# A change to a kernel

A Trainium2 kernel in raw Bass. Each change is traced through the code before it is run; then its result is given, and at the end why.

## The inputs

From the reference program:

~~~python
D_MODEL = 1024
BATCH = 1
SEQ = 512
DEPTH = 1
D_PLE = 256
HEAD_DIM = 64
ROPE_DIM = HEAD_DIM // 4
ROPE_THETA = 500000.0
N_HEADS_A = 8
N_HEADS_B = 8
WIDTH_A = N_HEADS_A * HEAD_DIM
WIDTH_B = N_HEADS_B * HEAD_DIM
N_IDX_HEADS = 8
IDX_DIM = 64
TOPK_MAX = 256
Q_BLOCK = 128
EPS = 1e-6
NEG = -1e30
SPLITS = (WIDTH_A, HEAD_DIM, HEAD_DIM, WIDTH_A,
          N_IDX_HEADS * IDX_DIM, IDX_DIM, N_IDX_HEADS,
          WIDTH_B, WIDTH_B, WIDTH_B, N_HEADS_B, WIDTH_B)
D_IN = sum(SPLITS)
ROPE_THETA_2 = 10000.0
BLOCK = 128
SWA_HEADS = 8
SWA_KV_HEADS = 2
SWA_GROUP = SWA_HEADS // SWA_KV_HEADS
WINDOW = 128
MLA_HEADS = 8
MLA_NOPE_DIM = 64
MLA_ROPE_DIM = 32
MLA_V_DIM = 64
MLA_QK_DIM = MLA_NOPE_DIM + MLA_ROPE_DIM
Q_LORA_RANK = 384
KV_LORA_RANK = 256
D_FF = -(-8 * D_MODEL // (3 * 256)) * 256
IN_WIDTH = int(sum(IN_SIZES))
IN_OFFSETS = [int(v) for v in np.cumsum(IN_SIZES)[:-1]]
_drawn_inputs = setup_inputs
def setup_inputs(seed=0):
    out = dict(first_inputs(seed))
    for name, value in second_inputs(seed + 1).items():
        if name != "x":
            out[name + "_2"] = value
    return out
def setup_inputs(seed=0):
    import zlib
    import numpy as np
    out = dict(_drawn_inputs(seed))
    spreads = {}
    factors = {'g_post': 4.427,
     'g_ple': 4.707,
     'mix_norm_g_2': 8.0,
     'swa_sinks_2': 182.463,
     'q_norm_g_2': 8.0,
     'kv_norm_g_2': 8.0,
     'ffn_norm_g_2': 5.708,
     'final_norm_g_2': 23.931}
    for name, (base, spread) in spreads.items():
        noise = np.random.default_rng([zlib.crc32(name.encode()), seed]).standard_normal(out[name].shape)
        drawn = base * np.exp(spread * noise) if base else spread * noise
        out[name] = __import__('jax').numpy.asarray(drawn.astype(out[name].dtype))
    for name, factor in factors.items():
        out[name] = (out[name] * factor).astype(out[name].dtype)
    return out
~~~

## The kernel

This version passes the check below. Parts that the changes do not touch are left out, as marked.

~~~python
from contextlib import ExitStack
import numpy as np
import concourse.bass as bass
from concourse import mybir
F32 = mybir.dt.float32
F32R = mybir.dt.float32r
BF16 = mybir.dt.bfloat16
ALU = mybir.AluOpType
ACT = mybir.ActivationFunctionType
P = 128
S = 512
NB = S // P
D = 1024
KD = D // P
DH = 64
H = 8
# ... lines 17 to 62 left out
    for n, half, freqs in (
        ("1", 8, f(500000.0) ** (-np.arange(8, dtype=f) / f(8))),
        ("2", 32, f(10000.0) ** (-np.arange(0, 64, 2, dtype=f) / f(64))),
        ("3", 16, f(10000.0) ** (-np.arange(0, 32, 2, dtype=f) / f(32))),
    ):
# ... lines 68 to 71 left out
def halves_apart():
    head, half, f = np.meshgrid(np.arange(H), np.arange(2), np.arange(DH // 2), indexing="ij")
    at = S // 2 * (head // 4) + P * half + DH // 2 * (head % 4) + f
# ... lines 75 to 82 left out
def plan_weights():
# ... lines 84 to 103 left out
    unit("ga", D, 4, [(w1, O_GA, WA)])
    unit("qa", D, 4, [(w1, O_QA, WA)])
    unit("gb", D, 4, [(w1, O_GB, WA)])
# ... lines 107 to 116 left out
    unit("sq", D, 4, [("w_swa_q", 0, 512)])
    unit("skv", D, 8, [(w2, O2_KV, 256)])
# ... lines 119 to 125 left out
    unit("ukv", KVR, 2, [("w_ukv_2", DH, DH)], H)
# ... lines 127 to 132 left out
        unit(f"wp{i}", D, 4, [("w_out_2", 512 * i, 512)])
    for i in range(DFF // 256):
        unit(f"f{i}", D, 4, [("w_gate_2", 256 * i, 256), ("w_up_2", 256 * i, 256)])
# ... lines 136 to 142 stand in the diff
        self.name, self.index = name, index
        self.units = [(h, b) for h in range(H) for b in range(NB)]
        self.keys = keys
# ... lines 146 to 152 left out
ATT = {n: Attn(n, i, k) for i, (n, k) in enumerate((("fox", causal_keys), ("dsa", causal_keys),
                                                    ("swa", band_keys), ("mla", causal_keys)))}
NU = NB * H
SIDE = {"fox": ("ga", "qa"), "dsa": ("m0", "m1"), "swa": ("n0", "n1"), "mla": ("n2", "n3")}
# ... lines 157 to 231 left out
def build(nc, dram, out):
    ctx = ExitStack()
    with ctx:
        def sb(name, shape, dt=F32):
            return ctx.enter_context(nc.sbuf_tensor(name, shape, dt))
        def sem(name):
            return ctx.enter_context(nc.semaphore(name))
        def place(name, offset, shape, dt=F32):
            with ExitStack() as st:
                if offset:
                    st.enter_context(nc.sbuf_tensor("below_" + name, [P, int(offset * 256)], F32))
                return st.enter_context(nc.sbuf_tensor(name, shape, dt))
# ... lines 244 to 267 left out
        sq = sb("sq", [P, 2, S])
# ... lines 269 to 296 left out
        sgM = [place(f"sgM{i}", at, [P, NB, S]) for i, at in enumerate((123, 0, 8, 92))]
# ... lines 298 to 303 left out
        yA, yB = place("yA", 72, [P, KD, S]), place("yB", 88, [P, KD, S])
        zH, zL = place("zH", 115, [P, NB, S], F32R), [place(f"zL{i}", at, [P, 2, S], F32R) for i, at in enumerate((16, 36))]
        z_hi1 = [t[:, j, :] for t in (zH, uH) for j in range(NB)]
# ... lines 307 to 313 stand in the diff
        kd2 = place("kd2", 60, [P, 2, 2, NB, P], F32R)
        skS = place("skS", 68, [P, 2, 2, S], F32R)
        vsS = place("vsS", 76, [P, 2, NB, 2, DH], F32R)
# ... lines 317 to 332 left out
        gates2 = ([sgN0[:, j, :] for j in range(NB)] + [sgN1[:, j, :] for j in range(NB)]
                  + [sq[:, 0, :], sq[:, 1, :], ssum[:], sgN2[:]] + [sgN3[:, j, :] for j in range(NB)])
# ... lines 335 to 352 left out
        w_landed = [sem(f"w_landed{i}") for i in range(2)]
        w_hi_ready, w_lo_ready, w_used = sem("w_hi_ready"), sem("w_lo_ready"), sem("w_used")
# ... lines 355 to 362 left out
        roped = sem("roped")
# ... lines 364 to 372 left out
        split_hi, split_lo, v_lo_ready = sem("split_hi"), sem("split_lo"), sem("v_lo_ready")
# ... lines 374 to 380 left out
        x_new, y_ready = sem("x_new"), sem("y_ready")
# ... lines 382 to 386 left out
        fin_bias, fin_inv = sem("fin_bias"), sem("fin_inv")
        half_scaled = [sem(f"half_scaled{i}") for i in range(2)]
        dve_step, act_step = sem("dve_step"), sem("act_step")
# ... lines 390 to 396 stand in the diff
            return ((tQ, tK), (oddQ, oddK))[j % 2][part][:, :].bitcast(F32R)
        def pair_lo(part, j):
            return (qbT, kbT)[part][:, j, :].bitcast(F32R)
# ... lines 400 to 412 left out
        def wait_used(eng, c):
            if c in LAST_OF:
                wait_filled(eng, LAST_OF[c], len(USE[LAST_OF[c]]) - 1)
            else:
                eng.wait_ge(w_used, sum(1 for i in range(c + 1) if i not in LAST_OF))
# ... lines 418 to 424 left out
        def p_views(a, i, pt, part):
            h, b = a.units[i]
            at = [p_place(a, h, kb, b) for kb in p_order(a, h, b)]
            step = at[1] - at[0] if len(at) > 1 else 1
            return pt[:, part, at[0]:at[-1] + 1:step, :]
        def t_view(a, i):
# ... lines 431 to 436 stand in the diff
            steps_ready, chunks_ready = ((qi_hi, w_hi_ready), (qi_lo, w_lo_ready))[part_]
            if k % 4 == 3:
                eng.wait_ge(chunks_ready, k // 4 + 1)
            else:
                eng.wait_ge(steps_ready, 3 * (k // 4) + k % 4 + 1)
        def qi_done(ins, part_, k):
            steps_ready, chunks_ready = ((qi_hi, w_hi_ready), (qi_lo, w_lo_ready))[part_]
# ... lines 444 to 449 left out
        landed, total = [], [0, 0]
        for c, (per, _, ps, _) in enumerate(CHUNKS):
            total[c % 2] += sum(16 * (per if heads > 1 else 1) for _, _, _, _, _, heads in ps) if c >= 2 else 0
            landed.append(total[c % 2])
        block = ctx.enter_context(nc.Block())
        @block.sync
        def _(sp_):
            sp_.dma_start(gv[:], dram["gains"]).then_inc(gains_landed, 16)
            xv = dram["xT"].rearrange("(k p) t -> p k t", p=P)
            def load(c):
                if c >= 2:
                    sp_.wait_ge(w_hi_ready, c - 1)
                    sp_.wait_ge(w_lo_ready, c - 1)
                per, n, ps, _ = CHUNKS[c]
                v = w_view(w_raw, c)
                for arr, r0, c0, w, off, heads in ps:
                    if heads > 1:
                        for k in range(per):
                            rows = dram[arr][0, r0 + k * P:r0 + (k + 1) * P, :].rearrange("p (h d) -> p h d", h=heads)
                            sp_.dma_start(v[:, k, :].rearrange("p (h d) -> p h d", h=heads),
                                          rows[:, :, c0:c0 + w]).then_inc(w_landed[c % 2], 16)
                        continue
                    src = dram[arr][0, r0:r0 + per * P, c0:c0 + w].rearrange("(k p) n -> p k n", p=P)
                    sp_.dma_start(v[:, :, off:off + w], src).then_inc(w_landed[c % 2], 16)
            def load_cum(h):
                sp_.dma_start(cB[:, h % 2, :], cum_dram[h:h + 1, :].broadcast_to([P, S])).then_inc(cum_landed[h % 2], 16)
            def stack_head(h):
                sp_.wait_ge(pair_hi_ready, 2 * (h // 2) + 2)
                sp_.wait_ge(pair_lo_ready, 2 * (h // 2) + 2)
                r = slice(DH * (h % 2), DH * (h % 2) + DH)
                hi, lo = ([f(p, h // 2)[r, :] for p in range(2)] for f in (pair_hi, pair_lo))
                for dst, top, bottom in ((fQ[:, h % 2, :], hi[0], lo[0]), (fK[:, h % 2, 0, :], hi[1], hi[1]),
                                         (fK[:, h % 2, 1, :], lo[1], lo[1])):
                    sp_.dma_start(dst[0:DH].bitcast(F32), top.bitcast(F32)).then_inc(head_landed[h % 2], 16)
                    sp_.dma_start(dst[DH:P].bitcast(F32), bottom.bitcast(F32)).then_inc(head_landed[h % 2], 16)
            arr, _, c0, w, _, _ = CHUNKS[0][2][0]
            for i in range(len(X_PIECES)):
                a, b = X_PIECES[i]
                sp_.dma_start(xT[:, a:b, :], xv[:, a:b, :]).then_inc(x_landed[i], 16)
                a, b = W_PIECES[i]
                src = dram[arr][0, a * P:b * P, c0:c0 + w].rearrange("(k p) n -> p k n", p=P)
                dst = w_raw[:, a // 4, 512 * (a % 4):512 * (a % 4) + 512 * (b - a)]
# ... lines 492 to 509 stand in the diff
                    sp_.dma_start(cst[:], dram["cst"][:, P:]).then_inc(cst_landed, 16)
                if c == UNITS["vb"][0]:
                    wait_emptied(sp_, "cum", 0)
                    sp_.dma_start(cum_dram, cT[:, :]).then_inc(cum_stored, 16)
                    sp_.wait_ge(cum_stored, 16)
                    for h in range(2):
                        load_cum(h)
                if c == UNITS["ga"][0] + 1:
                    for h in range(2):
                        stack_head(h)
                if c == UNITS["qa"][0]:
                    for h in range(2, H):
                        wait_emptied(sp_, "fox.l", NB * (h - 1) - 1)
                        load_cum(h)
                        stack_head(h)
                if c == UNITS["wo0"][0] + 1:
                    sp_.wait_ge(u_lo_ready, 16)
                    sp_.dma_start(xT[:], xv).then_inc(x_back, 16)
                if c == UNITS["ya0"][0]:
                    sp_.wait_ge(u_lo_ready, 8)
                    sp_.dma_start(pr[:], dram["pT"].rearrange("(k p) t -> p k t", p=P)).then_inc(p_landed, 16)
                if c == UNITS["skv"][0]:
                    sp_.wait_ge(x_new, 16)
                    sp_.dma_start(x_dram, xT[:].rearrange("p k t -> p (k t)")).then_inc(x_stored, 16)
                    wait_filled(sp_, "wo1", NB - 1)
                    sp_.dma_start(rot[:].rearrange("p c t -> p (c t)"), dram["rot"]).then_inc(rot_landed, 16)
                if c == UNITS["za0"][0]:
                    wait_emptied(sp_, "mla.o", H - 1)
                    sp_.dma_start(xT[:].rearrange("p k t -> p (k t)"), x_dram).then_inc(x_back, 16)
                if c == UNITS["down"][0] + 4:
                    sp_.wait_ge(ff_lo, NF)
                    sp_.dma_start(gfin[:], dram["final_norm_g_2"].broadcast_to([P, D])).then_inc(small_landed, 16)
            for b in range(NB):
                for half in (1, 0):
                    at = slice(S * half, S * half + S)
                    sp_.wait_ge(half_scaled[half], b + 1)
                    sp_.dma_start(out[0, b * P:(b + 1) * P, at], xr[:, b, at]).then_inc(stored, 16)
            sp_.wait_ge(stored, 32 * NB)
        @block.gpsimd
        def _(pool):
# ... lines 550 to 552 left out
            def lo_through(c_end):
                for c in range(next_chunk[0], min(c_end + 1, len(CHUNKS))):
                    n = CHUNKS[c][0] * CHUNKS[c][1]
                    if c == UNITS["pg0"][0] + 1:
                        pool.wait_ge(x_new, 5)
# ... lines 558 to 568 stand in the diff
                        continue
                    pool.wait_ge(w_hi_ready, c + 1)
                    pool.tensor_tensor(out=w_lo[:, c % 2, 0:n], in0=w_raw[:, c % 2, 0:n],
                                       in1=w_hi[:, c % 2, 0:n].bitcast(F32), op=ALU.subtract).then_inc(w_lo_ready, 1)
# ... lines 573 to 579 left out
            def lo_quarter(c, q):
                n = CHUNKS[c][0] * CHUNKS[c][1] // 4
                at = slice(q * n, q * n + n)
                if q == 0:
                    pool.wait_ge(w_hi_ready, c + 1)
                ins = pool.tensor_tensor(out=w_lo[:, c % 2, at], in0=w_raw[:, c % 2, at],
                                         in1=w_hi[:, c % 2, at].bitcast(F32), op=ALU.subtract)
# ... lines 587 to 589 left out
            def scale_rows(name, sc_):
                a = ATT[name]
                for i in range(NU):
# ... lines 593 to 599 left out
                    for n, at in enumerate(SIDE_LO[name]):
                        if i in at:
                            lo_quarter(UNITS[SIDE[name][1]][0] + n, at.index(i))
# ... lines 603 to 605 left out
            def split_pair(j):
                for p, t in enumerate((qbT, kbT)):
                    pool.wait_ge(pair_hi_ready, 2 * j + p + 1)
                    pool.tensor_tensor(out=pair_lo(p, j), in0=t[:, j, :], in1=pair_hi(p, j).bitcast(F32),
                                       op=ALU.subtract).then_inc(pair_lo_ready, 1)
            def split_head(h, parts=(0, 1)):
                for p in parts:
                    t, m_, n = ((mqT, mQ, MQK), (mkT, mK, DH))[p]
                    pool.wait_ge(mla_hi_ready, 2 * h + p + 1)
                    pool.tensor_tensor(out=m_[0:n, h % 2, 1, :], in0=t[0:n, h, :],
                                       in1=m_[0:n, h % 2, 0, :].bitcast(F32), op=ALU.subtract).then_inc(mla_lo_ready, 1)
# ... lines 617 to 635 left out
        def _(act):
            nxt = [2]
            def hi_through(c_end):
                for c in range(nxt[0], min(c_end + 1, len(CHUNKS))):
                    n = CHUNKS[c][0] * CHUNKS[c][1]
                    act.wait_ge(w_landed[c % 2], landed[c])
                    if c >= 2:
                        wait_used(act, c - 2)
                    act.activation(w_hi[:, c % 2, 0:n], w_raw[:, c % 2, 0:n], ACT.Copy).then_inc(w_hi_ready, 1)
                    nxt[0] = c + 1
# ... lines 646 to 652 left out
            def square(n, j, src):
                if summed(n, j) >= 2:
                    act.wait_ge(sum_ready, summed(n, j - 1))
                act.activation(sq[:, j % 2, :], src, ACT.Square).then_inc(sq_ready, 1)
            def rms(n):
                wait_filled(act, f"norm{n}", 0)
                empties(act.activation(rT[:], bank_of(f"norm{n}", 0)[:, 0:NB], ACT.Sqrt, scale=1.0 / D, bias=EPS),
                        f"norm{n}", 0)
            def hi_half(c, q):
                n = CHUNKS[c][0] * CHUNKS[c][1] // 2
                at = slice(q * n, q * n + n)
                if q == 0:
                    act.wait_ge(w_landed[c % 2], landed[c])
                    wait_used(act, c - 2)
                ins = act.activation(w_hi[:, c % 2, at], w_raw[:, c % 2, at], ACT.Copy)
                if q == 1:
                    ins.then_inc(w_hi_ready, 1)
                    nxt[0] = c + 1
                elif c in BY_DVE:
                    ins.then_inc(first_half_hi, 1)
            def silu(g, j):
                wait_emptied(act, ("ga", "gb")[g], j)
# ... lines 675 to 680 left out
            def split_head(h):
                if h >= 2:
                    wait_filled(act, "mla.l", NB * (h - 1) - 1)
                for t, m_, n in ((mqT, mQ, MQK), (mkT, mK, DH)):
                    act.activation(m_[0:n, h % 2, 0, :], t[0:n, h, :], ACT.Copy).then_inc(mla_hi_ready, 1)
            def exps(name, sc_, pt, rows):
                a = ATT[name]
                scale = MQK ** -0.5 if name == "mla" else DH ** -0.5
                for i in range(NU + LAG_PV + 1):
                    if i > LAG_PV and (i - LAG_PV) % NB == 0:
# ... lines 691 to 694 left out
                        act.activation(rows[:, :], bank_of(name + ".o", h)[DH:P, :], ACT.Copy).then_inc(rows_moved, 1)
                    if LAG_HI <= i < NU + LAG_HI:
# ... lines 697 to 700 left out
                        act.activation(p_views(a, u, pt, 0), t_view(a, u), ACT.Copy).then_inc(p_hi, 1)
# ... lines 702 to 722 left out
            def split_high(tm_, st, n_roped):
                act.wait_ge(roped, n_roped)
                for b in range(NB):
                    act.activation(st[:, b, :, 0:DH], tm_[:, b, :].rearrange("p (h d) -> p h d", h=H),
                                   ACT.Copy).then_inc(split_hi, 1)
            def once_high(dst, src):
                act.activation(dst, src, ACT.Copy).then_inc(split_hi, 1)
            def twice_high(dst, src):
                for c in range(2):
                    act.activation(dst[:, :, c * DH:(c + 1) * DH], src, ACT.Copy).then_inc(split_hi, 1)
# ... lines 733 to 735 left out
            for j in range(KD + 1):
                if j < KD:
                    act.wait_ge(x_landed[piece_of(X_PIECES, j)], 16)
                    act.activation(aH[:, j, :], xT[:, j, :], ACT.Copy, scale=gv[:, GV["pre"] + j:GV["pre"] + j + 1]).then_inc(a_hi_ready, 1)
# ... lines 740 to 757 left out
            act.activation(cum_table[:], tab("cum")[:, 3 * P:], ACT.Copy).then_inc(cum_rounded, 1)
# ... lines 759 to 781 left out
            for b in range(NB):
                wait_filled(act, "vb", b)
                act.activation(vbS[:, b, :, 0, :], bank_of("vb", b)[:].rearrange("p (h d) -> p h d", h=H), ACT.Copy,
                               scale=rT[:, b:b + 1]).then_inc(split_hi, 1)
# ... lines 786 to 798 left out
            for i in range(8):
                act.wait_ge(u_mul, i + 1)
                act.activation(uH[:, i, :], tmp[:, i % 2, :], ACT.Copy).then_inc(u_hi_ready, 1)
# ... lines 802 to 813 left out
            def sums_high(base, y, z_hi, next_y, next_w):
                for t in range(KD):
# ... lines 816 to 820 left out
                    act.activation(z_hi[t], y[:, t, :], ACT.Copy).then_inc(u_hi_ready, 1)
            sums_high(0, yA, z_hi1, "yb1", "wo0")
            for j in range(2):
                act.wait_ge(p_landed, 16)
                act.activation(pH[:, j, :], pr[:, j, :], ACT.Copy).then_inc(p_hi_ready, 1)
# ... lines 826 to 832 left out
            hi_half(UNITS["pg0"][0], 0)
            rms(2)
            hi_half(UNITS["pg0"][0], 1)
            for j in range(NB):
                evac("e", j, eT[:, j, :])
            for j in range(KD):
                act.wait_ge(x_new, j + 1)
                act.activation(aH[:, j, :], xT[:, j, :], ACT.Copy).then_inc(a_hi_ready, 1)
# ... lines 841 to 843 left out
                if j == 2:
                    hi_through(UNITS["pg0"][0] + 1)
            for n in range(2):
                ahead(f"pg{n}")
                for j in range(NB):
                    t = 4 * n + j
                    if t >= 2:
                        act.wait_ge(y_ready, t - 1)
# ... lines 852 to 854 left out
                    if t >= 1:
                        act.wait_ge(y_ready, t)
                        square(3, t - 1, oT[:, t - 1, :])
            halves = (slice(0, S // 2), slice(S // 2, S))
# ... lines 859 to 862 left out
            act.wait_ge(last_y, 1)
            act.activation(sq[:, 1, halves[0]], oT[:, 7, halves[0]], ACT.Square).then_inc(last_square, 1)
            act.wait_ge(y_ready, 8)
# ... lines 866 to 878 stand in the diff
                evac("sq", j, tm2[:, j, :])
            act.wait_ge(rt_ready, 4)
            ahead("skv")
            for b in range(NB):
                evac("skv", b, skv[:, b, :], src=bank_of("skv", b)[:, 0:256], scale=rT[:, b:b + 1])
            hi_through(UNITS["skv"][0] + UNITS["skv"][1] + 1)
# ... lines 885 to 900 stand in the diff
                        act.wait_ge(ql_sq, 4 * n + b - 1)
                    act.activation(sq[:, b % 2, 0:w], t[:, b, 0:w], ACT.Square,
                                   accum_out=qs[:, n, b:b + 1]).then_inc(ql_sq, 1)
                act.wait_ge(ql_sq, 4 * n + 4)
                act.activation(qs[:, n, 4:8], qs[:, n, 0:4], ACT.Sqrt, scale=1.0 / w, bias=EPS).then_inc(ql_r, 1)
            hi_through(UNITS["n0"][0] + 1)
            for stage, tiles, dst, g, base in (("t.cq", 3, cqH, "q", 0), ("t.ck", 2, ckH, "kv", 3)):
                for j in range(tiles):
                    wait_filled(act, stage, j)
                    act.activation(dst[:, j, :], bank_of(stage, j)[:], ACT.Copy,
# ... lines 911 to 913 left out
            def heads_out(u, j, t):
                wait_filled(act, u, j)
                act.activation(t[0:DH, 2 * j, :], bank_of(u, j)[0:DH, :], ACT.Copy)
                empties(act.activation(t[0:DH, 2 * j + 1, :], bank_of(u, j)[DH:P, :], ACT.Copy), u, j)
            def values_high(b):
                wait_filled(act, "ukv", b)
                act.activation(mvS[:, b, :, 0, :], bank_of("ukv", b)[:].rearrange("p (h d) -> p h d", h=H),
                               ACT.Copy).then_inc(split_hi, 1)
# ... lines 922 to 927 left out
            for q in range(2):
                hi_half(UNITS["ukv"][0], q)
            for j in range(NB):
                if j == NB - 1:
                    hi_through(UNITS["n2"][0])
# ... lines 933 to 938 left out
            hi_through(UNITS["n2"][0] + 1)
# ... lines 940 to 946 left out
            for i in range(8):
                o = (oA, oB)[i // 4]
                act.wait_ge(*att_done("swa" if i < 4 else "mla"))
                act.activation(uH2[:, i, :], o[:, i % 4, :], ACT.Copy).then_inc(u_hi_ready, 1)
# ... lines 951 to 956 left out
            for j in range(KD):
# ... lines 958 to 960 left out
                act.activation(aH[:, j, :], xT[:, j, :], ACT.Copy, scale=gv[:, GV["ffn"] + j:GV["ffn"] + j + 1]).then_inc(a_hi_ready, 1)
# ... lines 962 to 964 left out
            for f in range(DFF // 256):
# ... lines 966 to 969 left out
                for j in range(2):
                    t = 2 * f + j
                    act.wait_ge(ff_prod, t + 1)
                    act.activation(fH[:, t, :], fg[:, j, :], ACT.Copy).then_inc(ff_hi, 1)
            hi_through(len(CHUNKS) - 1)
            for b in range(NB):
# ... lines 976 to 986 left out
                act.activation(xr[:, b, 0:S], xr[:, b, 0:S], ACT.Copy, scale=qs[:, 1, 4 + b:5 + b]).then_inc(half_scaled[0], 1)
        @block.vector
        def _(dve):
# ... lines 990 to 994 left out
            def once_low(dst, hi, src):
                splits[0] += 1
                dve.wait_ge(split_hi, splits[0])
                dve.tensor_tensor(out=dst, in0=src, in1=hi.bitcast(F32), op=ALU.subtract).then_inc(split_lo, 1)
            def mult(o, a, b):
                return dve.tensor_tensor(out=o, in0=a, in1=b, op=ALU.mult)
            def add_sq(n, j):
                dve.wait_ge(sq_ready, 8 * (n - 1) + j + 1)
                if j == 0:
                    if n > 1:
                        wait_filled(dve, f"norm{n - 1}", 0)
                    dve.tensor_copy(ssum[:], sq[:, 0, :]).then_inc(sum_ready, 1)
                else:
                    dve.wait_ge(sum_ready, summed(n, j))
                    dve.tensor_tensor(out=ssum[:], in0=ssum[:], in1=sq[:, j % 2, :], op=ALU.add).then_inc(sum_ready, 1)
            def rms(n, meanwhile=None):
                wait_emptied(dve, f"norm{n}", 0)
                dve.reciprocal(rT[:], rT[:]).then_inc(rt_ready, 1)
                dve.wait_ge(rt_ready, n)
                for b in range(NB):
                    ins = dve.tensor_scalar(rB[:, b * P:(b + 1) * P], ident[:], rT[:, b:b + 1], None, ALU.mult)
                ins.then_inc(diag_ready, 1)
                if meanwhile:
                    meanwhile()
                wait_filled(dve, f"norm{n}", 1)
                if n == 3:
                    return
                empties(dve.tensor_copy(rB[:], bank_of(f"norm{n}", 1)[:]), f"norm{n}", 1)
                wait_emptied(dve, f"norm{n}", 1)
# ... lines 1024 to 1106 left out
            splits = [0]
            def low_half(c, q):
                n = CHUNKS[c][0] * CHUNKS[c][1] // 2
                at = slice(q * n, q * n + n)
                if q == 0:
                    dve.wait_ge(w_lo_ready, c)
                    dve.wait_ge(first_half_hi, BY_DVE.index(c) + 1)
                else:
                    dve.wait_ge(w_hi_ready, c + 1)
                ins = dve.tensor_tensor(out=w_lo[:, c % 2, at], in0=w_raw[:, c % 2, at],
                                        in1=w_hi[:, c % 2, at].bitcast(F32), op=ALU.subtract)
                if q == 1:
                    ins.then_inc(w_lo_ready, 1)
            def split_low(tm_, st):
                for b in range(NB):
                    splits[0] += 1
                    dve.wait_ge(split_hi, splits[0])
                    dve.tensor_tensor(out=st[:, b, :, DH:P], in0=tm_[:, b, :].rearrange("p (h d) -> p h d", h=H),
                                      in1=st[:, b, :, 0:DH].bitcast(F32), op=ALU.subtract).then_inc(split_lo, 1)
            def twice_low(dst, hi, src):
                splits[0] += 2
                dve.wait_ge(split_hi, splits[0])
                for c in range(2):
                    dve.tensor_tensor(out=dst[:, :, c * DH:(c + 1) * DH], in0=src,
                                      in1=hi[:, :, c * DH:(c + 1) * DH].bitcast(F32), op=ALU.subtract).then_inc(split_lo, 1)
            def blend(base, names, y, part, z_hi, z_lo, gates):
                def low(t):
                    dve.wait_ge(u_hi_ready, 2 * base + 8 + t + 1)
                    dve.tensor_tensor(out=z_lo[t], in0=y[:, t, :], in1=z_hi[t].bitcast(F32),
                                      op=ALU.subtract).then_inc(u_lo_ready, 1)
# ... lines 1137 to 1155 left out
            for j in range(KD + 1):
                if j < KD:
                    dve.wait_ge(a_hi_ready, j + 1)
                    dve.scalar_tensor_tensor(out=aL[:, j, :], in0=xT[:, j, :], scalar=gv[:, GV["pre"] + j:GV["pre"] + j + 1],
                                             in1=aH[:, j, :].bitcast(F32), op0=ALU.mult, op1=ALU.subtract).then_inc(a_lo_ready, 1)
# ... lines 1161 to 1197 left out
            dve.tensor_tensor(out=lf_parts[:, 1, :], in0=lf[:, 3, :], in1=lf_parts[:, 0, :].bitcast(F32),
                              op=ALU.subtract).then_inc(logf_ready, 1)
# ... lines 1200 to 1231 left out
            for b in range(NB):
# ... lines 1233 to 1235 left out
                dve.wait_ge(split_hi, splits[0])
# ... lines 1237 to 1256 left out
                gate_tile("gb", j, gB[:, j, :])
# ... lines 1258 to 1262 left out
            for i in range(9):
# ... lines 1264 to 1271 left out
                if i >= 1:
                    dve.wait_ge(u_hi_ready, i)
                    dve.tensor_tensor(out=uL[:, i - 1, :], in0=tmp[:, (i - 1) % 2, :],
                                      in1=uH[:, i - 1, :].bitcast(F32), op=ALU.subtract).then_inc(u_lo_ready, 1)
# ... lines 1276 to 1278 left out
            for j in range(2):
                dve.wait_ge(p_hi_ready, j + 1)
                dve.tensor_tensor(out=pL[:, j, :], in0=pr[:, j, :], in1=pH[:, j, :].bitcast(F32),
                                  op=ALU.subtract).then_inc(p_lo_ready, 1)
# ... lines 1283 to 1300 left out
            def low_x(n, j, gnext):
                dve.wait_ge(a_hi_ready, 8 * n + j + 1)
                g = 1.0 if gnext is None else gv[:, GV[gnext] + j:GV[gnext] + j + 1]
                dve.scalar_tensor_tensor(out=aL[:, j, :], in0=xT[:, j, :], scalar=g, in1=aH[:, j, :].bitcast(F32),
                                         op0=ALU.mult, op1=ALU.subtract).then_inc(a_lo_ready, 1)
            for j in range(8):
                add_sq(2, j)
            low_half(UNITS["pg0"][0], 0)
            rms(2, lambda: low_half(UNITS["pg0"][0], 1))
            dve.wait_ge(x_back, 16)
            residual(1, "post", None, None)
            for t in range(9):
                if t < 8:
                    wait_emptied(dve, "e", t)
                if t == 7:
                    add_sq(3, 6)
                    for half in range(2):
                        at = slice(half * S // 2, (half + 1) * S // 2)
# ... lines 1319 to 1322 left out
                        mult(oT[:, 7, at], sg[:, 1, at], eT[:, 7, at]).then_inc((last_y, y_ready)[half], 1)
                elif t < 7:
                    wait_emptied(dve, f"pg{t // 4}", t % 4)
                    mult(oT[:, t, :], sg[:, t % 2, :], eT[:, t, :]).then_inc(y_ready, 1)
                    if t >= 1:
                        add_sq(3, t - 1)
# ... lines 1329 to 1335 stand in the diff
            link(mult(rot[:, 0, :], rot[:, 0, :], rB[:]))
            link(mult(rot[:, 1, :], rot[:, 1, :], rB[:]))
            for j in (0, 2):
                for x in (j, j + 1):
                    wait_emptied(dve, "sq", x)
                rope_halves(tm2[:, j, :], tm2[:, j + 1, :], rot[:, 0, :], rot[:, 1, :], rpq[:, 0, :], rpq[:, 1, :])
# ... lines 1342 to 1353 stand in the diff
                dve.wait_ge(ql_r, n + 1)
                link(dve.reciprocal(qs[:, n, 4:8], qs[:, n, 4:8]))
                for b in range(NB):
# ... lines 1357 to 1359 left out
            for stage, tiles, hi, lo, g, base in (("t.cq", 3, cqH, cqL, "q", 0), ("t.ck", 2, ckH, ckL, "kv", 3)):
                for j in range(tiles):
                    dve.wait_ge(c_hi_ready, base + j + 1)
                    empties(dve.scalar_tensor_tensor(
                        out=lo[:, j, :], in0=bank_of(stage, j)[:], scalar=gv[:, GV[g] + j:GV[g] + j + 1],
                        in1=hi[:, j, :].bitcast(F32), op0=ALU.mult, op1=ALU.subtract), stage, j)
# ... lines 1366 to 1376 left out
            for q in range(2):
                low_half(UNITS["ukv"][0], q)
# ... lines 1379 to 1381 left out
            for i in range(2):
                dve.tensor_tensor(out=mK[DH:MQK, i, 1, :], in0=krS[DH:MQK, :], in1=mK[DH:MQK, i, 0, :].bitcast(F32),
                                  op=ALU.subtract).then_inc(kr_split, 1)
# ... lines 1385 to 1391 left out
            for b in range(NB):
                splits[0] += 1
                dve.wait_ge(split_hi, splits[0])
                empties(dve.tensor_tensor(out=mvS[:, b, :, 1, :], in0=bank_of("ukv", b)[:].rearrange("p (h d) -> p h d", h=H),
                                          in1=mvS[:, b, :, 0, :].bitcast(F32), op=ALU.subtract), "ukv", b)
# ... lines 1397 to 1402 left out
            for i in range(8):
# ... lines 1404 to 1407 left out
                dve.tensor_tensor(out=uL2[:, i, :], in0=o[:, i % 4, :], in1=uH2[:, i, :].bitcast(F32),
                                  op=ALU.subtract).then_inc(u_lo_ready, 1)
# ... lines 1410 to 1420 left out
            for f in range(DFF // 256):
# ... lines 1422 to 1432 left out
                for j in range(2):
                    t = 2 * f + j
                    dve.wait_ge(ff_hi, t + 1)
                    dve.tensor_tensor(out=fL[:, t, :], in0=fg[:, j, :], in1=fH[:, t, :].bitcast(F32),
                                      op=ALU.subtract).then_inc(ff_lo, 1)
# ... lines 1438 to 1450 left out
        def _(pe):
# ... lines 1452 to 1472 left out
            def part(unit, c, j, in_hi, in_lo, token_major, in_ready, k_first, k0, k1, turn=(ROUNDED, REST)):
                first, n_chunks, total, n = UNITS[unit]
                if k0 == 0 and j == 0 and ROUNDED in turn:
                    pe.wait_ge(w_hi_ready, c + 1)
# ... lines 1477 to 1523 left out
            def spread(n, busy=0):
                o = open_bank(f"norm{n}", 1)
                keep_busy(o, busy)
                pe.wait_ge(diag_ready, n)
                fills(pe.matmul(o[:], ones[:], rB[:], start=True, stop=True), f"norm{n}", 1)
# ... lines 1529 to 1538 left out
            def attention(name, scores, values, sc_, pt, v_stage=None):
                a = ATT[name]
                for i in range(NU + LAG_PV + 1):
# ... lines 1542 to 1567 left out
                    if i >= LAG_PV + NB - 1 and (i - LAG_PV + 1) % NB < 2:
# ... lines 1569 to 1576 left out
                        for kb in ((0, 3), (1, 2))[half]:
                            q0, q1 = a.queries(kb)
                            cols = slice(q0 * P, q1 * P)
                            at = p_place(a, h, kb, q0)
# ... lines 1581 to 1636 left out
            pe.wait_ge(split_lo, NB)
            for j in range(NB):
                for t in range(3 * j, min(3 * j + 3, H)):
                    turn_tile("t.qi", t, lambda b: spI[:, b, t, :].bitcast(F32))
                if j >= 2:
                    if j == 2:
                        pe.wait_ge(split_lo, NB + 2)
# ... lines 1644 to 1663 left out
            pe.wait_ge(split_lo, NB + 4)
# ... lines 1665 to 1669 left out
            for jb in range(NB):
                later = cum_table[:, 0:S - jb * P]
                for part_ in range(2):
                    ins = pe.matmul(o[0:H, jb * P:S], lf_parts[:, part_, jb * H:(jb + 1) * H], later,
                                    start=(jb == 0 and part_ == 0), stop=(jb == NB - 1 and part_ == 1), skip_group_check=True)
# ... lines 1675 to 1681 left out
            first = UNITS["gb"][0]
            for k in range(CHUNKS[first][0]):
                for j in range(NB):
                    part("gb", first, j, aH, aL, False, None, 0, k, k + 1)
            for j in range(H):
                if j == 0:
                    pe.wait_ge(split_lo, 2 * NB + 5)
                turn_tile("t.qa", j, lambda b: spA[:, b, j, :].bitcast(F32))
                if j % 2:
                    part("gb", first + 1, j // 2, aH, aL, False, None, 0, 0, CHUNKS[first + 1][0])
# ... lines 1692 to 1698 left out
            for n, u in enumerate(("ya0", "yb0", "ya1", "yb1")):
# ... lines 1700 to 1709 left out
            spread(2)
            for j in range(NB, KD):
                part("e", e_chunk, j, pH, pL, False, None, 0, 0, 2)
# ... lines 1713 to 1726 stand in the diff
            pe.wait_ge(ql_scaled, 4)
            for j in range(3):
                turn_tile("t.cq", j, lambda b: ql[:, b, j * P:(j + 1) * P])
            pe.wait_ge(ql_scaled, 8)
# ... lines 1731 to 1737 stand in the diff
                      lambda h, kb: vsS[:, h // 4, kb, :, :], sc2, pT2)
            pe.wait_ge(roped, 7 + NB)
            turn_tile("t.kr", 0, lambda b: kvl[:, b, KVR:KVR + MR], rows=MR)
# ... lines 1741 to 1745 left out
            first = UNITS["ukv"][0]
            for j in range(NB):
                part("ukv", first, j, ckH, ckL, True, None, 0, 0, CHUNKS[first][0])
# ... lines 1749 to 1755 left out
            attention("mla", mla_scores,
                      lambda h, kb: mvS[:, kb, h, :, :], sc2, pT2, "ukv")
            for n, u in enumerate(("za0", "zb0", "za1", "zb1")):
# ... lines 1759 to 1766 left out
            for j in range(NB):
                part("f0", first + 1, j, aH, aL, False, a_ready(3), 0, 0, CHUNKS[first + 1][0])
                if j == 1:
                    spread(5)
# ... lines 1771 to 1779 left out
            for c in range(first, first + n_chunks):
                pe.wait_ge(w_hi_ready, c + 1)
# ... lines 1782 to 1820 left out
~~~

## The check

Each version is built for the chip and then run in the instruction-level simulator with its race detector on. The run must end, and the outputs must be finite and agree with the reference within bounds. A version can fail by a data race, a semaphore race, a deadlock, NaN or inf, wrong values, a read of memory that it has not written, or a refusal by the build. The simulator fills memory that was never written with NaN and refuses most reads of bytes that still belong to an earlier tile.

## Change 1, to the kernel above

~~~diff
--- before.py
+++ after.py
@@ -136,7 +136,7 @@
     unit("down", DFF, 2, [("w_down_2", 0, D)])
     return chunks, units
 CHUNKS, UNITS = plan_weights()
-BY_DVE = [UNITS["ga"][0] + 1, UNITS["gb"][0] + 1, UNITS["pg0"][0], UNITS["sq"][0] + 1, UNITS["ukv"][0]]
+BY_DVE = [UNITS["ga"][0] + 1, UNITS["gb"][0] + 1, UNITS["pg0"][0], UNITS["sq"][0] + 1, UNITS["skv"][0], UNITS["ukv"][0]]
 LAST_OF = {f + n - 1: name for name, (f, n, _, _) in UNITS.items()}
 class Attn:
     def __init__(self, name, index, keys):
@@ -307,7 +307,7 @@
         z_lo1 = [zL[j // 2][:, j % 2, :] for j in range(NB)] + [uL[:, j, :] for j in range(NB)]
         pT2 = place("pT2", 0, [P, 2, PT_W, P], F32R)
         tm2 = place("tm2", 16, [P, NB, S])
-        qH, qL = place("qH", 24, [P, NB, S], F32R), place("qL", 32, [P, NB, S], F32R)
+        qH = place("qH", 24, [P, NB, S], F32R)
         rot = place("rot", 40, [P, 2, S])
         sqS = place("sqS", 40, [P, H, S], F32R)
         skv = place("skv", 56, [P, NB, 256])
@@ -390,7 +390,7 @@
         first_half_hi = sem("first_half_hi")
         last_gate, last_y, last_square = sem("last_gate"), sem("last_y"), sem("last_square")
         rows_moved = sem("rows_moved")
-        rot_landed, sq_stacked = sem("rot_landed"), sem("sq_stacked")
+        rot_landed, q_hi_moved, q_lo_moved = sem("rot_landed"), sem("q_hi_moved"), sem("q_lo_moved")
         x_dram = nc.dram_tensor("x_scratch", (P, KD * S), F32, kind="Internal").ap()
         cum_dram = nc.dram_tensor("cum_scratch", (H, S), F32, kind="Internal").ap()
         def pair_hi(part, j):
@@ -431,6 +431,8 @@
             h, b = a.units[i]
             n = (a.keys(b)[1] - a.keys(b)[0]) * P
             return bank_of(a.name + ".t", i)[:, 0:n].rearrange("p (k q) -> p k q", q=P)
+        def rows_of(h, half):
+            return slice(DH // 2 * (h % 4), DH // 2 * (h % 4 + 1)), 2 * (h // 4) + half
         def qi_step(buf, k):
             return buf[:, k // 4, 512 * (k % 4):512 * (k % 4) + 512]
         def qi_ready(eng, part_, k):
@@ -492,18 +494,7 @@
                 sp_.dma_start(dst.rearrange("p (k n) -> p k n", n=w), src).then_inc(qi_landed[i], 16)
             sp_.dma_start(bfg[:], dram["b_forget"].broadcast_to([P, H])).then_inc(small_landed, 16)
             sp_.dma_start(snk[:, 0, :], dram["swa_sinks_2"].broadcast_to([P, H])).then_inc(small_landed, 16)
-            def stack_queries():
-                sp_.wait_ge(split_lo, 3 * NB + 5)
-                q = DH // 2
-                for h in range(H):
-                    r = slice(q * (h % 4), q * (h % 4) + q)
-                    for n, part_ in enumerate((qH, qL)):
-                        for half in range(2):
-                            at = slice(DH * n + q * half, DH * n + q * half + q)
-                            sp_.dma_start(sqS[at, h, :].bitcast(F32), part_[r, 2 * (h // 4) + half, :].bitcast(F32)).then_inc(sq_stacked, 16)
             for c in range(2, len(CHUNKS)):
-                if c == UNITS["n0"][0] + 1:
-                    stack_queries()
                 load(c)
                 if c == UNITS["sm"][0]:
                     sp_.dma_start(ident[:], dram["cst"][:, 0:P]).then_inc(cst_landed, 16)
@@ -558,11 +549,12 @@
                     if c == UNITS["sq"][0] + 1:
                         pool.wait_ge(w_landed[c % 2], landed[c])
                         wait_used(pool, c - 2)
-                        pool.wait_ge(w_hi_ready, c)
                         for q in range(2):
-                            at = slice(q * n // 2, (q + 1) * n // 2)
+                            at = slice(q * n // 4, (q + 1) * n // 4)
+                            if q == 1:
+                                pool.wait_ge(y_ready, 8)
                             ins = pool.tensor_copy(w_hi[:, c % 2, at], w_raw[:, c % 2, at])
-                            ins.then_inc((first_half_hi, w_hi_ready)[q], 1)
+                        ins.then_inc(first_half_hi, 1)
                     if c in BY_DVE:
                         pool.wait_ge(w_lo_ready, c + 1)
                         next_chunk[0] = c + 1
@@ -866,13 +858,15 @@
             act.activation(sq[:, 1, halves[1]], oT[:, 7, halves[1]], ACT.Square).then_inc(sq_ready, 1)
             act.activation(qs[:, 0, 0:1], ones[:, 0:1], ACT.Sqrt)
             rms(3)
-            nxt[0] = UNITS["sq"][0] + 2
+            act.wait_ge(w_landed[(UNITS["sq"][0] + 1) % 2], landed[UNITS["sq"][0] + 1])
+            wait_used(act, UNITS["sq"][0] - 1)
+            hi_half(UNITS["sq"][0] + 1, 1)
             for j in range(KD):
                 act.wait_ge(x_new, 8 + j + 1)
                 act.activation(aH[:, j, :], xT[:, j, :], ACT.Copy, scale=gv[:, GV["mix"] + j:GV["mix"] + j + 1]).then_inc(a_hi_ready, 1)
                 square(4, j, xT[:, j, :])
-            act.wait_ge(w_hi_ready, UNITS["sq"][0] + 2)
-            hi_through(UNITS["skv"][0])
+            for q in range(2):
+                hi_half(UNITS["skv"][0], q)
             rms(4)
             ahead("sq")
             for j in range(NB):
@@ -885,16 +879,28 @@
             act.wait_ge(roped, 6)
             for j in range(NB):
                 once_high(qH[:, j, :], tm2[:, j, :])
+            moves = [(h, half) for h in range(H) for half in range(2)]
+            def move_high(at, to):
+                act.wait_ge(split_hi, 5 * NB + 1)
+                for h, half in moves[at:to]:
+                    r, t = rows_of(h, half)
+                    act.activation(sqS[DH // 2 * half:DH // 2 * (half + 1), h, :], qH[r, t, :].bitcast(F32), ACT.Copy).then_inc(q_hi_moved, 1)
+            move_high(0, 8)
             act.wait_ge(roped, 6 + NB)
             for kv in range(2):
                 twice_high(kd2[:, kv, 0], skv[:, :, kv * DH:(kv + 1) * DH])
             for kv in range(2):
                 once_high(vsS[:, kv, :, 0, :], skv[:, :, (2 + kv) * DH:(3 + kv) * DH])
             for n, (u, t, w) in enumerate((("ql", ql, QR), ("kvl", kvl, KVR))):
+                if n == 1:
+                    hi_through(UNITS[u][0] + 1)
+                    move_high(12, 16)
                 ahead(u)
                 full = CHUNKS[UNITS[u][0]][1]
                 for b in range(NB):
                     evac(u, b, t[:, b, :], src=bank_of(u, b)[:, 0:full], scale=rT[:, b:b + 1])
+                    if n == 0 and b in (1, 2):
+                        move_high(6 + 2 * b, 8 + 2 * b)
                 for b in range(NB):
                     wait_emptied(act, u, b)
                     if 4 * n + b >= 2:
@@ -1329,7 +1335,8 @@
             low_half(UNITS["sq"][0] + 1, 0)
             rms(3, lambda: low_half(UNITS["sq"][0] + 1, 1))
             residual(2, "ple", 4, "mix")
-            rms(4)
+            low_half(UNITS["skv"][0], 0)
+            rms(4, lambda: low_half(UNITS["skv"][0], 1))
             dve.wait_ge(small_landed, 32)
             link(dve.tensor_scalar(snk[:, 1, :], snk[:, 0, :], -1.0, None, ALU.mult))
             dve.wait_ge(rot_landed, 16)
@@ -1342,12 +1349,18 @@
             for b in range(NB):
                 wait_emptied(dve, "skv", b)
                 rope_block(skv[:, b, 0:2 * DH].rearrange("p (h d) -> p h d", h=2), b, 2, 32, "2", rp2)
-            for j in range(NB):
-                once_low(qL[:, j, :], qH[:, j, :], tm2[:, j, :])
+            splits[0] += NB
+            rotated_split = splits[0]
             for kv in range(2):
                 twice_low(kd2[:, kv, 1], kd2[:, kv, 0], skv[:, :, kv * DH:(kv + 1) * DH])
             for kv in range(2):
                 once_low(vsS[:, kv, :, 1, :], vsS[:, kv, :, 0, :], skv[:, :, (2 + kv) * DH:(3 + kv) * DH])
+            dve.wait_ge(split_hi, rotated_split)
+            for h in range(H):
+                for half in range(2):
+                    r, t = rows_of(h, half)
+                    dve.tensor_tensor(out=sqS[DH + DH // 2 * half:DH + DH // 2 * (half + 1), h, :], in0=tm2[r, t, :],
+                                      in1=qH[r, t, :].bitcast(F32), op=ALU.subtract).then_inc(q_lo_moved, 1)
             for j in range(4):
                 evac("t.sk", j, skS[:, j // 2, j % 2, :])
             for n, (t, w) in enumerate(((ql, QR), (kvl, KVR))):
@@ -1713,14 +1726,14 @@
             gemm("pg0", aH, aL, False, a_ready(1), by_rows=True)
             gemm("pg1", aH, aL, False)
             norm(3, 1)
-            spread(3, 1)
+            spread(3, 2)
             keep_busy(open_bank("sq", 0), 2)
             gemm("sq", aH, aL, False, a_ready(2), lambda: norm(4), by_rows=True)
             spread(4)
             gemm("skv", aH, aL, True)
             gemm("ql", aH, aL, True)
             gemm("kvl", aH, aL, True)
-            pe.wait_ge(split_lo, 3 * NB + 9)
+            pe.wait_ge(split_lo, 2 * NB + 9)
             for j in range(4):
                 turn_tile("t.sk", j, lambda b: kd2[:, j // 2, j % 2, b, :].bitcast(F32))
             side("swa", 0, 8)
@@ -1731,7 +1744,8 @@
             for j in range(2):
                 turn_tile("t.ck", j, lambda b: kvl[:, b, j * P:(j + 1) * P])
             side("swa", 8, SIDE_FIRST["swa"])
-            pe.wait_ge(sq_stacked, 64 * H)
+            pe.wait_ge(q_hi_moved, 2 * H)
+            pe.wait_ge(q_lo_moved, 2 * H)
             for j in range(4):
                 wait_emptied(pe, "t.sk", j)
             attention("swa", stacked(lambda h: sqS[:, h, :], lambda h, m: skS[:, h // 4, m, :]),
~~~

### Trace

1. Hunks in order.
 - `BY_DVE` gains `UNITS["skv"][0]` before ukv.
 - `qL` (32 to 40 KiB) is dropped.
 - `sq_stacked` becomes `q_hi_moved` and `q_lo_moved`. `rows_of` is new.
 - SP loses `stack_queries`.
 - Pool copies only the first half of `w_hi` for sq+1, as two quarters with one `first_half_hi` increment.
 - Act does the other half of sq+1, then skv in halves, then `move_high` into `sqS`, plus one `hi_through`.
 - DVE does the skv low halves, and subtracts straight into `sqS` instead of `qL`.
 - PE: `spread(3, 2)`, `split_lo` wait 2*NB+9, and two waits of 2*H.

2. Chunk numbers. `unit("sq", D, 4, ...)` has 8 K tiles at 4 per chunk, so two chunks. With k = `UNITS["sq"][0]`, skv is k+2. Each chunk holds 2048 columns (4*512, 8*256). Pool writes 0:512 and 512:1024, and Act's `hi_half(k+1, 1)` writes 1024:2048. These tile the chunk exactly.

3. Does `first_half_hi` count right? The sequence is ga+1, gb+1, pg0 (Act), sq+1 (Pool), skv (Act), ukv (Act), so values 1 to 6. `BY_DVE.index(c) + 1` gives 4 for sq+1, 5 for skv and 6 for ukv.
 Can Pool's increment meet the pg0 wait? Pool now has `pool.wait_ge(y_ready, 8)`, and the eighth `y_ready` is a DVE instruction after `low_half(UNITS["pg0"][0], 0)`.
 Can Act's fifth increment stand in for Pool's fourth? Act reaches it after `act.wait_ge(x_new, 8 + j + 1)` up to 16. Those come from `residual(2, ...)`, queued behind DVE's wait for 4. Neither swap is possible.

4. The first Pool quarter has no increment of its own. Each Q7 core takes its share of instruction N before N+1, and the Trainium skill's GPSIMD reference says completion needs all eight cores. The second copy's completion therefore covers the first on every partition.

5. Is `w_hi_ready` now too weak for PE? Act increments it to k+2 after only its own half, and `part` waits `w_hi_ready, c + 1`. Pool's half could be missing if nothing else held PE. However `gemm("sq", ..., a_ready(2), ...)` needs `aH` tiles of round 2. Act writes those after `x_new` 9, DVE produces that in `residual(2)`, and DVE has by then passed `first_half_hi` 4 in `low_half(k+1, 0)`. The chain Pool, DVE, Act, PE orders the copy before any sq matmul.
 The order of `w_hi_ready` increments is also simpler: all on Act, where Pool previously made one.

6. Act's second half of sq+1 is called with q=1, which has no waits inside `hi_half`. The new lines supply them: `w_landed[...]` with `landed[k+1]`, and `wait_used(act, k-1)`, which is c-2. `nxt[0]` becomes k+2, then k+3 after skv. Later `ahead("skv")` takes k+3 and `hi_through(UNITS["skv"][0] + UNITS["skv"][1] + 1)` starts at k+4, so no chunk is done twice.

7. Could the skv halves deadlock? Act `hi_half(k+2, 0)` wants skv landed and chunk k used. SP's `load(k+2)` waits both ready counts at k+1, which are chunk k's. PE's use of chunk k needs `a_hi` and `a_lo` of round 2; the lows belong to `residual(2)`, before DVE's `low_half(UNITS["skv"][0], 0)`. All squares for norm 4 precede Act's halves.
 In `rms(4, ...)`, DVE first waits for Act's `rms(4)`, which follows both Act halves, then runs the lambda needing `w_hi_ready` k+3. That is already given. No cycle appears.
 Pool meets skv through `if c in BY_DVE: pool.wait_ge(w_lo_ready, c + 1)` and skips its own subtraction, so `w_lo_ready` gets a single increment there. Slot reuse of `w_lo` is covered by Act's `wait_used` of chunk k before increment 5.

8. Pool blocking on `y_ready` 8: the e, pg0 and pg1 chunks lie before k+1, so their lows are already issued. SP's load of k+3 waits `w_lo_ready` k+2, DVE's increment, which also protects Pool's read of `w_raw`.

9. Does 5*NB+1 = 21 match `split_hi` after `qH`? The `split_lo` wait 2*NB+5 = 13 shows 13 splits through spA. The `vbS` highs add 4 without a `split_lo` (their low ends elsewhere), giving 17, and four `once_high` give 21. Some of those producers are left out, so the 13 is inferred from the PE waits, but it agrees. Act's wait then orders its `qH` writes before its reads.

10. Geometry. Old: `r = q*(h%4)`, tile `2*(h//4)+half`, destination `DH*n + q*half`. New high: `DH//2*half`; new low: `DH + DH//2*half`; `rows_of` gives the same source. For h=0 half=0: rows 0:32 of tile 0 to 0:32 and 64:96. For h=5 half=1: rows 32:64 of tile 3 to 32:64 and 96:128. For h=7 half=1: rows 96:128 of tile 3.
 DVE's two inputs `tm2[r, t, :]` and `qH[r, t, :]` start in one quadrant, so the held and hang rule for unequal inputs is not met. All starts are multiples of 32 and each view has 32 partitions.
 Both writers output F32R from F32 views.

11. Move coverage. `move_high(0, 8)`, then b=1 gives (8, 10), b=2 gives (10, 12), then (12, 16). Sixteen increments equal 2*H. DVE's double loop gives sixteen too. PE waits for both before `attention("swa", ...)`.

12. Overlaps. `sqS` covers 40 to 56 KiB; `rot` covers 40 to 44. Act's first move writes heads 0 to 3 (40 to 48) early. Is `rot` still read? Act passed `act.wait_ge(roped, 6)`. The later 7+NB wait for kr fits 4 earlier ropes, 2 query pairs, NB for skv, then 1, so 6 is the second `rope_halves`, the last shown reader of `rot`. DVE is strict FIFO.
 `rp2` is used by the skv rope after that; its placement and those of other tiles are left out, so nothing is concluded against them. `skv` starts at 56, just beyond.

13. DVE now reads `tm2` later, after the kd2 and vsS lows. `splits[0] += NB` keeps later counts in step: `twice_low` waits 23 and 25, `once_low` 26 and 27, then `rotated_split` = 21 is already met. The shown writer of 16 to 32 KiB after this point (`pT2` from 0) follows the swa scores, which follow `q_lo_moved`.

14. `split_lo` loses NB: 2*NB+5 plus four kd2 lows is 2*NB+9 = 17, the new PE wait. The vsS lows have no direct PE wait, but DVE issues them before `evac("t.sk", ...)`, and PE waits for t.sk to be emptied.

15. `hi_through(UNITS["kvl"][0] + 1)` needs the last ql chunk used. Act has emptied ql by then, and SP's load needs only counts for chunk kvl-1. `spread(3, 2)` adds filler work to a bank that `start=True` then overwrites.

16. Weighing: no fault found. The riskiest new access is PE's read of the Pool half of `w_hi` under an Act increment; `a_ready(2)` closes it through `dve.wait_ge(first_half_hi, ...)`. Remaining doubt lies in early writes to 40 to 56 KiB beside hidden placements. The forecast is a pass.

Verdict before the run: it passes the check (chance of passing: 84 in 100).

### Result

The version passed the check. It also gave the right result on a Trainium2 chip.

## Why change 1 passed

A near version failed with a data race:

~~~text
RaceCondition: Single-core race (core 0)
READ(qH) without proper synchronization with prior op WRITE(qH) which is Activation instruction #413, but this READ is only synchronized with Activation instructions through #406.
Prior Instruction I-1950 : ACT Activation wait:S[roped]>=6 out=[dt.float32r@qH_set:[[2048, 128], [1, 512]]] in=[dt.float32@tm2_set:[[2048, 128], [1, 512]], 0, 1, 0] func=ActivationFunctionType.Copy  update:S[split_hi]++1
Current Instruction I-1955 : ACT Activation wait:S[split_hi]>=17 out=[dt.float32r@sqS_set:[[4096, 32], [1, 512]]] in=[dt.float32@qH_set:[[2048, 32], [1, 512]], 0, 1, 0] func=ActivationFunctionType.Copy  update:S[q_hi_moved]++1
~~~

From that version to this one:

~~~diff
--- before.py
+++ after.py
@@ -882,5 +882,5 @@
             moves = [(h, half) for h in range(H) for half in range(2)]
             def move_high(at, to):
-                act.wait_ge(split_hi, 3 * NB + 5)
+                act.wait_ge(split_hi, 5 * NB + 1)
                 for h, half in moves[at:to]:
                     r, t = rows_of(h, half)
~~~

The easiest place to break is `move_high`. Act writes `qH` with four `once_high(qH[:, j, :], tm2[:, j, :])`, then reads those bytes back as the input of its own moves into `sqS`. Program order on Activation is not enough for the checker here: the message demands synchronization although both instructions are Activation. The Trainium skill's VectorE page likewise measured stale same-engine reads, including a ScalarE accumulator output used as the next `scale`.

The line that holds is `act.wait_ge(split_hi, 5 * NB + 1)`, with NB = 4 a wait for 21. The four `qH` highs carry the count from 17 to 21, so all of them have completed.

The near version waited for `3 * NB + 5`, which is 17. I-1955 prints `wait:S[split_hi]>=17` and is synchronized only through Activation #406. The write I-1950 is #413 and itself makes `update:S[split_hi]++1`. Its increment therefore comes after 17, and the wait was already met before any `qH` tile was written.

DVE's read is guarded by the same count: `rotated_split` is taken after `splits[0] += NB`. PE is held by `q_hi_moved` and `q_lo_moved` at `2 * H`, the 16 moves each engine makes.

The trace in hindsight. Step 9 decided it: 17 before the `qH` highs, 21 after. It rested on left-out lines, taking 13 splits from PE's `split_lo` wait and adding 4 for `vbS`. The near message supports 17 as the count before I-1950. Step 9 named the ordering of `qH` writes before reads, yet step 16 ranked the Pool half of `w_hi` as riskier.

Steps 7 and 12 also leaned on unprinted code: the body of `residual`, the count behind `roped` 6, and tiles placed in 40 to 56 KiB. The simulator pass settles the open doubt about early `sqS` writes for the checker. The chip result was right in a separate run.

To carry over. When an engine is made to read back tiles it has just written, recount the semaphore from the first increment, including those with no matching low-part increment, and check that the wait covers the last write of those tiles.
